# First pair of last-group down-projection tiles on the tensor engine, taken out of the loop and interleaved around the arrival of the last hidden blocks

A Trainium2 kernel in raw Bass, reviewed for correctness before it was run.

## The reference

~~~python
import jax, jax.numpy as jnp
from jax import lax
import numpy as np
D_MODEL = 1024
BATCH = 1
SEQ = 512
DEPTH = 2
DEC_BATCH = 8
DEC_SEQ = 16
PAST_LEN = 256
CHUNK = 64
N_HEADS = 8
HEAD_DIM = 64
ATT_W = N_HEADS * HEAD_DIM
IDX_HEADS = 4
IDX_DIM = 64
TOPK_MAX = 256
CONV_W = 512
CONV_K = 3
D_FF = 2816
Q_BLOCK = 64
ROPE_THETA = 10000.0
EPS = 1e-6
NEG = -1e30
IDX_SCALE = (IDX_DIM ** -0.5) * (IDX_HEADS ** -0.5)
IN_SIZES = (ATT_W, ATT_W, ATT_W, IDX_HEADS * IDX_DIM, IDX_DIM, IDX_HEADS, CONV_W, CONV_W, CONV_W, 2 * D_MODEL)
W_IN_COLS = sum(IN_SIZES)
kernel_name = 'dsa_shortconv_macaron_stream_step'
def rms_norm(x, g):
    xf = x.astype(jnp.float32)
    y = xf * lax.rsqrt(jnp.mean(xf * xf, axis=-1, keepdims=True) + EPS)
    return (y * g.astype(jnp.float32)).astype(x.dtype)
def half_swiglu(x, g, w_up, w_down):
    h = rms_norm(x, g)
    a, b = jnp.split(h @ w_up, 2, axis=-1)
    return x + 0.5 * ((jax.nn.silu(a) * b) @ w_down)
def rope(x, pos):
    half = x.shape[-1] // 2
    freqs = ROPE_THETA ** (-jnp.arange(half, dtype=jnp.float32) / half)
    ang = pos.astype(jnp.float32)[:, None] * freqs[None, :]
    cos = jnp.cos(ang)[:, None, :]
    sin = jnp.sin(ang)[:, None, :]
    xf = x.astype(jnp.float32)
    x1, x2 = xf[..., :half], xf[..., half:]
    return jnp.concatenate([x1 * cos - x2 * sin, x1 * sin + x2 * cos], axis=-1).astype(x.dtype)
def dsa_attend(q, qi, wi, k_all, v_all, ki_all, q_pos, k_pos, top_k):
    B = q.shape[0]
    s_idx = jnp.einsum('bthd,bsd->bths', qi, ki_all).astype(jnp.float32)
    score = jnp.einsum('bths,bth->bts', jax.nn.relu(s_idx), wi.astype(jnp.float32)) * IDX_SCALE
    q_chunk = q_pos // CHUNK
    k_chunk = k_pos // CHUNK
    adm = k_chunk[None, :] <= q_chunk[:, None]
    score = jnp.where(adm[None], score, NEG)
    _, idx = lax.top_k(score, top_k)
    valid = k_chunk[idx] <= q_chunk[None, :, None]
    bidx = jnp.arange(B)[:, None, None]
    k_sel = k_all[bidx, idx]
    v_sel = v_all[bidx, idx]
    logits = jnp.einsum('bthd,btkhd->bhtk', q, k_sel).astype(jnp.float32) * (HEAD_DIM ** -0.5)
    logits = jnp.where(valid[:, None], logits, NEG)
    p = jax.nn.softmax(logits, axis=-1).astype(v_sel.dtype)
    return jnp.einsum('bhtk,btkhd->bthd', p, v_sel)
def sparse_attention(q, qi, wi, k_all, v_all, ki_all, q_pos, k_pos, top_k):
    B, T = q.shape[0], q.shape[1]
    if T <= Q_BLOCK:
        return dsa_attend(q, qi, wi, k_all, v_all, ki_all, q_pos, k_pos, top_k)
    nb = T // Q_BLOCK
    def blk(a):
        return jnp.moveaxis(a.reshape((B, nb, Q_BLOCK) + a.shape[2:]), 1, 0)
    xs = (blk(q), blk(qi), blk(wi), q_pos.reshape(nb, Q_BLOCK))
    out = lax.map(lambda s: dsa_attend(s[0], s[1], s[2], k_all, v_all, ki_all, s[3], k_pos, top_k), xs)
    return jnp.moveaxis(out, 0, 1).reshape(B, T, N_HEADS, HEAD_DIM)
def split_cols(p):
    offs = []
    acc = 0
    for s in IN_SIZES[:-1]:
        acc += s
        offs.append(acc)
    return jnp.split(p, offs, axis=-1)
def layer(x, pos, k_past, v_past, ki_past, conv_past,
          ffn1_norm, ffn1_up, ffn1_down, mix_norm, w_in, conv_w, w_branch, w_out,
          ffn2_norm, ffn2_up, ffn2_down):
    B, T, _ = x.shape
    x = half_swiglu(x, ffn1_norm, ffn1_up, ffn1_down)
    h = rms_norm(x, mix_norm)
    q, k, v, qi, ki, wi, cb, cc, cx, gates = split_cols(h @ w_in)
    q = rope(q.reshape(B, T, N_HEADS, HEAD_DIM), pos)
    k = rope(k.reshape(B, T, N_HEADS, HEAD_DIM), pos)
    v = v.reshape(B, T, N_HEADS, HEAD_DIM)
    qi = rope(qi.reshape(B, T, IDX_HEADS, IDX_DIM), pos)
    ki = rope(ki[:, :, None, :], pos)[:, :, 0, :]
    u = cc * cx
    if k_past is None:
        k_all, v_all, ki_all = k, v, ki
        k_pos = pos
        conv_prev = jnp.zeros((B, CONV_K - 1, CONV_W), u.dtype)
    else:
        k_all = jnp.concatenate([k_past, k], axis=1)
        v_all = jnp.concatenate([v_past, v], axis=1)
        ki_all = jnp.concatenate([ki_past, ki], axis=1)
        k_pos = jnp.arange(k_all.shape[1])
        conv_prev = conv_past
    top_k = min(TOPK_MAX, k_all.shape[1] // 4)
    o_att = sparse_attention(q, qi, wi, k_all, v_all, ki_all, pos, k_pos, top_k).reshape(B, T, ATT_W)
    u_pad = jnp.concatenate([conv_prev, u], axis=1)
    y_conv = conv_w[0] * u_pad[:, 0:T]
    for j in range(1, CONV_K):
        y_conv = y_conv + conv_w[j] * u_pad[:, j:j + T]
    o_conv = cb * y_conv
    y_a = o_att @ w_branch[:ATT_W]
    y_b = o_conv @ w_branch[ATT_W:]
    g_a, g_b = jnp.split(jax.nn.sigmoid(gates), 2, axis=-1)
    x = x + (g_a * y_a + g_b * y_b) @ w_out
    x = half_swiglu(x, ffn2_norm, ffn2_up, ffn2_down)
    return x, k, v, ki, u_pad[:, -(CONV_K - 1):]
def setup_inputs(seed: int = 0) -> dict:
    key = jax.random.key(seed)
    ks = jax.random.split(key, 20)
    f = jnp.float32
    def w(k, shape, fan_in):
        return jax.random.normal(k, shape, f) * (fan_in ** -0.5)
    def gain(k, shape):
        return 1.0 + 0.01 * jax.random.normal(k, shape, f)
    return {
        'x_prompt': jax.random.normal(ks[0], (BATCH, SEQ, D_MODEL), f),
        'x_sample': jax.random.normal(ks[1], (DEC_BATCH, DEC_SEQ, D_MODEL), f),
        'cache_k': jax.random.normal(ks[2], (DEPTH, DEC_BATCH, PAST_LEN, N_HEADS, HEAD_DIM), f),
        'cache_v': jax.random.normal(ks[3], (DEPTH, DEC_BATCH, PAST_LEN, N_HEADS, HEAD_DIM), f),
        'cache_kidx': jax.random.normal(ks[4], (DEPTH, DEC_BATCH, PAST_LEN, IDX_DIM), f),
        'state_conv': jax.random.normal(ks[5], (DEPTH, DEC_BATCH, CONV_K - 1, CONV_W), f),
        'ffn1_norm': gain(ks[6], (DEPTH, D_MODEL)),
        'ffn1_up': w(ks[7], (DEPTH, D_MODEL, 2 * D_FF), D_MODEL),
        'ffn1_down': w(ks[8], (DEPTH, D_FF, D_MODEL), D_FF),
        'mix_norm': gain(ks[9], (DEPTH, D_MODEL)),
        'w_in': w(ks[10], (DEPTH, D_MODEL, W_IN_COLS), D_MODEL),
        'conv_w': w(ks[11], (DEPTH, CONV_K, CONV_W), CONV_K),
        'w_branch': w(ks[12], (DEPTH, ATT_W + CONV_W, D_MODEL), ATT_W),
        'w_out': w(ks[13], (DEPTH, D_MODEL, D_MODEL), D_MODEL),
        'ffn2_norm': gain(ks[14], (DEPTH, D_MODEL)),
        'ffn2_up': w(ks[15], (DEPTH, D_MODEL, 2 * D_FF), D_MODEL),
        'ffn2_down': w(ks[16], (DEPTH, D_FF, D_MODEL), D_FF),
        'final_norm': gain(ks[17], (D_MODEL,)),
    }
def reference(x_prompt, x_sample, cache_k, cache_v, cache_kidx, state_conv,
              ffn1_norm, ffn1_up, ffn1_down, mix_norm, w_in, conv_w, w_branch, w_out,
              ffn2_norm, ffn2_up, ffn2_down, final_norm):
    pos_p = jnp.arange(x_prompt.shape[1])
    pos_s = cache_k.shape[2] + jnp.arange(x_sample.shape[1])
    xp, xs = x_prompt, x_sample
    kp, vp, kip, cp = [], [], [], []
    kss, vss, kis, cs = [], [], [], []
    for i in range(DEPTH):
        wts = (ffn1_norm[i], ffn1_up[i], ffn1_down[i], mix_norm[i], w_in[i], conv_w[i],
               w_branch[i], w_out[i], ffn2_norm[i], ffn2_up[i], ffn2_down[i])
        xp, k1, v1, ki1, c1 = layer(xp, pos_p, None, None, None, None, *wts)
        xs, k2, v2, ki2, c2 = layer(xs, pos_s, cache_k[i], cache_v[i], cache_kidx[i], state_conv[i], *wts)
        kp.append(k1); vp.append(v1); kip.append(ki1); cp.append(c1)
        kss.append(k2); vss.append(v2); kis.append(ki2); cs.append(c2)
    y_prompt = rms_norm(xp, final_norm)
    y_sample = rms_norm(xs, final_norm)
    return (y_prompt, y_sample,
            jnp.stack(kp), jnp.stack(vp), jnp.stack(kip), jnp.stack(cp),
            jnp.stack(kss), jnp.stack(vss), jnp.stack(kis), jnp.stack(cs))
_drawn_inputs = setup_inputs
def setup_inputs(seed=0):
    import zlib
    import numpy as np
    out = dict(_drawn_inputs(seed))
    spreads = {}
    factors = {'ffn1_norm': 4.025,
     'ffn2_norm': 51.784,
     'final_norm': 188.797,
     'mix_norm': 3.648,
     'cache_k': 3.185,
     'cache_v': 4.357}
    for name, (base, spread) in spreads.items():
        noise = np.random.default_rng([zlib.crc32(name.encode()), seed]).standard_normal(out[name].shape)
        drawn = base * np.exp(spread * noise) if base else spread * noise
        out[name] = __import__('jax').numpy.asarray(drawn.astype(out[name].dtype))
    for name, factor in factors.items():
        out[name] = (out[name] * factor).astype(out[name].dtype)
    return out
~~~

## The kernel before

This version passed the check below.

Parts that the change does not touch are left out, as marked.

~~~python
from contextlib import ExitStack
import numpy as np
import concourse.bass as bass
from concourse import mybir
D_MODEL, SEQ, DEPTH, STREAMS, NEW, PAST = 1024, 512, 2, 8, 16, 256
HEADS, HD, ATT_W = 8, 64, 512
IDX_HEADS, CONV_W, D_FF = 4, 512, 2816
EPS = 1e-6
TOP_PROMPT = min(256, SEQ // 4)
TOP_STREAM = min(256, (PAST + NEW) // 4)
P = 128
T = SEQ + STREAMS * NEW
KEYS = PAST + NEW
HALF = T // 2
KB = D_MODEL // P
TT = T // P
FB = D_FF // P
GROUPS = [6, 6, 6, 4]
AB = ATT_W // P
CB = CONV_W // P
PLAIN = 3
SPLIT_GROUPS = 3
HIDDEN = list(range(6)) + [6 * g + i for g in range(1, SPLIT_GROUPS) for i in (0, 3, 1, 4, 2, 5)] + list(range(6 * SPLIT_GROUPS, FB))
JOBS = [("up", p) for p in range(PLAIN, 7)] + [("down", d) for d in range(KB // 2)]
# ... lines 25 to 27 left out
NJ = len(JOBS)
UPS, DOWNS = FB - PLAIN, SPLIT_GROUPS * KB // 2
assert NJ % 2 and UPS + DOWNS == NJ
LAST = GROUPS[SPLIT_GROUPS]
LAST_AT = FB - LAST
GROUP_AT = [sum(2 * n + KB for n in GROUPS[:g]) for g in range(len(GROUPS) + 1)]
WAITING = tuple(6 * g for g in range(1, SPLIT_GROUPS + 1))
# ... lines 35 to 56 left out
FFN_WEIGHTS = 2 * FB + KB * len(GROUPS)
FFN_TILES = 2 * PLAIN + KB
FFN_RES = 2 * PLAIN + KB
Q_AT, V_AT = 3, 3 + 2 * AB + 1
PROJ = V_AT + KB // 2 + 3 * CB
PROJ_RES = 3 + 2 * AB + 1 + 3 * CB
MIX_TILES = PROJ + 3 * KB + KB
FFN1_AT, MIX_AT, FFN2_AT = 0, FFN_TILES, FFN_TILES + MIX_TILES
GATE_AT = MIX_AT + PROJ
OUT_AT = GATE_AT + 3 * KB
WEIGHTS = 2 * FFN_WEIGHTS + MIX_TILES
TILES = 2 * FFN_TILES + MIX_TILES
MIX_RES, GATE_RES = FFN_RES, FFN_RES + PROJ_RES
OUT_RES, FFN2_RES = GATE_RES + 2 * KB, GATE_RES + 3 * KB
RESULTS = FFN2_RES + FFN_RES
ALL_TILES = DEPTH * WEIGHTS
NEG = -1e30
TAKEN = -3.0e38
MASK = -float(2 ** 100)
IDX_UNITS = [(t, h) for t in (3, 2, 1) for h in range(IDX_HEADS)] + [(4, h) for h in range(IDX_HEADS)]
IDX_COLS = {1: 2 * P, 2: 3 * P, 3: 4 * P, 4: PAST + P}
SLOTS = IDX_COLS[4] + (-TOP_STREAM) % 8
ROUNDS = {1: TOP_PROMPT // 8, 2: TOP_PROMPT // 8, 3: TOP_PROMPT // 8, 4: (TOP_STREAM + 7) // 8}
NROUNDS = max(ROUNDS.values())
ATT_UNITS, ITEMS = [], []
# ... lines 82 to 87 left out
NU, NI, PAIRS = len(ATT_UNITS), len(ITEMS), HEADS // 2
ITEM_OF = [i for i, units in enumerate(ITEMS) for _ in units]
PROMPT_BEFORE = [sum(k == "prompt" for k, _, _ in ATT_UNITS[:u]) for u in range(NU)]
CONV_AT, CONV_RES = GATE_AT - 3 * CB, GATE_RES - 3 * CB
assert GATE_AT % 2 == FFN_TILES % 2 == PLAIN * 2 % 2 == TILES % 2 == RESULTS % 2 == MIX_AT % 2 == MIX_RES % 2 == CONV_AT % 2 == CONV_RES % 2 == 0
EARLY_CONV = 6
HALF_TILES = (Q_AT, Q_AT + 1)
UNITS_AFTER = [0, 0, 0, 1, 1, 2, 2, 2]
SPREAD_AFTER = 1
BOTH_TILES = 5
SUM_BEFORE = 5
PART = T // 4
BEFORE_V = 5
LATE_CONV = 3 * CB - EARLY_CONV
ACT_SQUARES = 5
Y_PARTS = [(0, 0, 2), (0, 2, 4)] + [(_j, 0, 4) for _j in range(1, KB - 1)] + [(KB - 1, 0, 2), (KB - 1, 2, 4)]
SUM_ORDER = ((0, 1, 5), (2, 6, 3, 7, 4))
WARM_UP = 3
DOUBLE = 30
PIECES = [[] for _ in range(NU + 3)]
# ... lines 108 to 111 left out
LATE_DEAL = {_t: ((2, 4 if _t == 2 else 3), (4, 5), 5) if _t < 4 else ((1, 2), (3, 4), 3) for _t in range(LATE_CONV)}
LATE_DONE = {_s: _t for _s in range(NU + 3) for _t, _c in PIECES[_s] if _c == KB - 1}
F = mybir.dt.float32
R = mybir.dt.float32r
B16 = mybir.dt.bfloat16
ALU = mybir.AluOpType
ACT = mybir.ActivationFunctionType
AX = mybir.AxisListType.X
def build(nc, wts, x_in, gains_in, cos_in, sin_in, ident_in, bmask_in, convw_in, state_in,
          kcache_in, vcache_in, kidx_in, y_out, k_out, v_out, ki_out, conv_out):
    ctx = ExitStack()
    with ctx:
# ... lines 124 to 215 left out
        G_AT = {"T1": 0, "T3": 1, "T2": 2, "T4": 3}
# ... lines 217 to 243 left out
        lin = [ctx.enter_context(nc.psum_tensor(f"lin{i}", [P, 2, 512], F)) for i in range(2)]
        bank = ctx.enter_context(nc.psum_tensor("bank", [P, 4, 512], F))
# ... lines 246 to 257 left out
        spread_out = bank[:, 0:4, 0:PART]
        def res(slot):
            return lin[slot][:, :, 0:HALF]
        class Signal:
            def __init__(self, name, per_layer, ahead=0):
                self.sem = ctx.enter_context(nc.semaphore(name))
# ... lines 264 to 266 left out
        raw_in = [ctx.enter_context(nc.semaphore(f"raw_in{i}")) for i in range(2)]
        consts_in = ctx.enter_context(nc.semaphore("consts_in"))
        gains_landed = ctx.enter_context(nc.semaphore("gains_landed"))
        x_landed = [ctx.enter_context(nc.semaphore(f"x_landed{j}")) for j in range(KB)]
# ... lines 271 to 307 left out
        first_squares = ctx.enter_context(nc.semaphore("first_squares"))
        more_squares = ctx.enter_context(nc.semaphore("more_squares"))
        gain_in_place = ctx.enter_context(nc.semaphore("gain_in_place"))
# ... lines 311 to 381 left out
        half_left = ctx.enter_context(nc.semaphore("half_left"))
        half_squared = ctx.enter_context(nc.semaphore("half_squared"))
        y_scaled = ctx.enter_context(nc.semaphore("y_scaled"))
        y_stored = ctx.enter_context(nc.semaphore("y_stored"))
        ident_in_place = ctx.enter_context(nc.semaphore("ident_in_place"))
        ones_set = ctx.enter_context(nc.semaphore("ones_set"))
# ... lines 388 to 407 left out
        NCONST = 2
        @block.sync
        def _(sp):
# ... lines 411 to 417 left out
            def load(L, n, weight, after_odd=None, cols=KB * P):
                if after_odd is None:
                    sp.wait_ge(lo_ready.sem, lo_ready.count(L, n - 1))
                else:
                    pair_free(L, after_odd)
# ... lines 423 to 437 left out
            load_job(0, 0, 0)
            def load_ffn(L, f, n0, w0):
                for n in range(2, 2 * PLAIN):
                    load(L, n0 + n, w0 + n)
                q, n1 = f * NJ, n0 + 2 * PLAIN
                for k in range(1, NJ):
                    if k == 1:
                        sp.wait_ge(lo_ready.sem, lo_ready.count(L, n1))
                    load_job(L, q + k, w0)
                for j in range(KB):
# ... lines 448 to 464 left out
        def _(pool):
            def low(L, k, i=0, half=None, tokens=None, alone=False, all_cols=KB * P):
                cols = slice(0, all_cols) if half is None else slice(half * KB * P // 2, (half + 1) * KB * P // 2)
                pool.wait_ge(hi_ready.sem, hi_ready.count(L, k + 1) + 2 * i)
# ... lines 469 to 473 left out
                if half != 0 or alone:
                    ins.then_inc(lo_ready.sem, 1)
            def normalise(L, u):
                n = unit_columns(u)
# ... lines 478 to 510 left out
            def low_strip(L, q, name):
# ... lines 512 to 515 left out
                nc.gpsimd.tensor_tensor(strip_lo[name][:, cols], raw_pair[k % 2][:, block_, cols],
                                        strip_hi[name][:, cols].bitcast(F), ALU.subtract).then_inc(strip_ready[name].sem, 1)
            def ffn(L, f, n0):
                n, q = n0 + 2 * PLAIN, f * NJ
                for k in range(n0, n):
                    low(L, k, tokens=(2, KB)[k] if L == f == 0 and k < 2 else None)
                for k in range(NJ):
# ... lines 523 to 528 left out
                for k in range(KB):
                    low(L, n + k, all_cols=LAST * P)
            for L in range(DEPTH):
                ffn(L, 0, FFN1_AT)
                for k in range(Q_AT + 3):
                    if k in HALF_TILES:
                        low(L, MIX_AT + k, half=0, alone=True)
                    else:
                        low(L, MIX_AT + k)
                with pool.Fori(0, (CONV_AT - MIX_AT - Q_AT - 3) // 2) as i:
                    for k in range(2):
                        low(L, MIX_AT + Q_AT + 3 + k, i)
# ... lines 541 to 578 left out
                low(L, GATE_AT + 3)
                with pool.Fori(0, (FFN2_AT - GATE_AT - 4) // 2) as i:
                    for k in range(2):
                        low(L, GATE_AT + 4 + k, i)
                ffn(L, 1, FFN2_AT)
        @block.tensor
        def _(pe):
            def passes(out, s, c, rhs_hi, rhs_lo, first, last):
                whi, wlo = w_hi[:, s, c * P:(c + 1) * P], w_lo[:, s, c * P:(c + 1) * P]
                for n, (w, a) in enumerate(((whi, rhs_hi), (whi, rhs_lo), (wlo, rhs_hi))):
# ... lines 589 to 591 left out
                return ins
            def linear(L, n, m, s, hi, lo, blocks=KB, before_last=None, out=None, after_block=None, frees_rows=False):
                out = res(s) if out is None else out
                pe.wait_ge(evacuated.sem, evacuated.count(L, m - 1))
                pe.wait_ge(lo_ready.sem, lo_ready.count(L, n + 1))
                for c in range(blocks):
                    if before_last and c == blocks - 1:
                        before_last()
                    ins = passes(out, s, c, hi[:, c, :], lo[:, c, :], c == 0, c == blocks - 1)
                    if after_block:
                        after_block()
                    if frees_rows and c == 3:
                        ins.then_inc(first_rows_free.sem, 1)
                ins.then_inc(tile_done.sem, 1)
            def first_linear(L, n, m, p):
                s = n % 2
                pe.wait_ge(evacuated.sem, evacuated.count(L, m - 1))
                pe.wait_ge(lo_ready.sem, lo_ready.count(L, n + 1))
                for c in range(KB):
                    if c == SUM_BEFORE:
                        sum_squares(L, p)
                    pe.wait_ge(h_ready.sem, h_ready.count(L, (p - 1) * KB + c + 1))
                    ins = passes(res(m % 2), s, c, h_hi[:, c, :], h_lo[:, c, :], c == 0, c == KB - 1)
                ins.then_inc(tile_done.sem, 1)
            def value_tile(L, j):
                n = MIX_AT + V_AT + j
                pe.wait_ge(lo_ready.sem, lo_ready.count(L, n + 1))
                for c in range(2):
                    w = [z[:, n % 2, c * ATT_W:(c + 1) * ATT_W] for z in (w_hi, w_lo)]
                    for t in range(TT):
                        tok = [z[:, 2 * j + c, t * P:(t + 1) * P] for z in (h_hi, h_lo)]
                        for i, (a, b) in enumerate(((0, 0), (0, 1), (1, 0))):
                            ins = nc.tensor.matmul(value_banks[t], tok[a], w[b], start=j == c == i == 0,
                                                   stop=2 * j + c == KB - 1 and i == 2)
                ins.then_inc(tile_done.sem, 1)
            def sum_squares(L, p):
                pe.wait_ge(acc_done.sem, acc_done.count(L, p * KB))
                for g in range(4):
                    ins = nc.tensor.matmul(bank[32 * g:32 * g + 32, 2, 0:PART], ones[:, 0:1].to_broadcast([P, 32]),
                                           acc[:, g * PART:(g + 1) * PART], start=True, stop=True)
                ins.then_inc(sum_done.sem, 1)
            def sum_last_squares():
# ... lines 634 to 655 left out
            def opening_pair():
                def half_products(s, w, a, c, first=False, last=False):
                    for half in range(2):
                        ins = nc.tensor.matmul(lin[s][:, half, 0:HALF], w[:, s, c * P:(c + 1) * P],
# ... lines 660 to 679 left out
                for s in range(2):
                    for c in range(BOTH_TILES, KB) if s else ():
                        half_products(s, w_hi, h_hi, c)
                        half_products(s, w_hi, h_lo, c)
                    pe.wait_ge(lo_ready.sem, lo_ready.count(0, s + 1))
                    for c in range(KB):
                        ins = half_products(s, w_lo, h_hi, c, last=c == KB - 1)
                    ins.then_inc(tile_done.sem, 1)
                    if s == 0:
                        spread_r(0, 0)
            def spread_r(L, p):
                pe.wait_ge(newton.sem, newton.count(L, 5 * p))
                for g in range(4):
                    rows = slice(32 * g, 32 * g + 32)
                    ins = nc.tensor.matmul(bank[:, g, 0:PART], pick[rows, 0:1].to_broadcast([32, P]),
                                           root_inv[rows, :], start=True, stop=True)
                ins.then_inc(spread_done.sem, 1)
            def second_linear(L, n, m, p):
                blocks = iter(range(KB))
                def after_block():
                    if next(blocks) == SPREAD_AFTER:
                        spread_r(L, p)
                linear(L, n, m, n % 2, h_hi, h_lo, out=res(m % 2), after_block=after_block)
            def product(L, q, name):
                f, k = job(q)
# ... lines 705 to 711 left out
                for c in range(blocks):
# ... lines 713 to 725 left out
                    if first_of_group:
                        if name in ("M1", "M2", "M3"):
                            pe.wait_ge(g_ready.sem, g_ready.count(L, f * FB + of_block(group_of_down(k), name != "M1", c) + 1))
                        else:
                            pe.wait_ge(g_sums_ready.sem, g_sums_ready.count(L, 3 * (SPLIT_GROUPS * f + group_of_down(k)) + c + 1))
                    for n, (i, j) in enumerate(((0, 0), (0, 1), (1, 0))):
                        ins = nc.tensor.matmul(out, w[i][:, c * P:(c + 1) * P], a[j],
                                               start=opens and c == n == 0, stop=c == blocks - 1 and n == 2,
                                               skip_group_check=True)
                ins.then_inc(product_done[name].sem, 1)
            def left_free(L, f, k):
# ... lines 737 to 780 left out
            def first_job(L, f, q, m):
                pe.wait_ge(T_ready.sem, T_ready.count(L, 4 * f + 1))
                m6(L, q)
                pe.wait_ge(B_ready.sem, B_ready.count(L, 3 * f + 1))
                m1(L, q)
                pe.wait_ge(T_ready.sem, T_ready.count(L, 4 * f + 2))
                m5(L, q)
                pe.wait_ge(B_ready.sem, B_ready.count(L, 3 * f + 2))
                m2(L, q)
                pe.wait_ge(T_ready.sem, T_ready.count(L, 4 * f + 3))
                m7(L, q)
                m1(L, q + 1)
                pe.wait_ge(T_ready.sem, T_ready.count(L, 4 * f + 4))
                m4(L, q)
                pe.wait_ge(evacuated.sem, evacuated.count(L, m))
                m6(L, q + 1)
                pe.wait_ge(B_ready.sem, B_ready.count(L, 3 * f + 3))
                m3(L, q)
                m2(L, q + 1)
                m7(L, q + 1)
                m5(L, q + 1)
            def jobs(L, f, q, m):
                first_job(L, f, q, m)
                for k in range(2, NJ):
                    m1(L, q + k)
                    m4(L, q + k - 1)
                    m6(L, q + k)
                    m3(L, q + k - 1)
                    m2(L, q + k)
                    m7(L, q + k)
                    m5(L, q + k)
                m4(L, q + NJ - 1)
                pe.wait_ge(g_made.sem, g_made.count(L, ups(f, NJ - 2)))
                m3(L, q + NJ - 1)
            def ffn(L, f, n0, m0):
                q = f * NJ
                if L == f == 0:
                    opening_pair()
                else:
                    first_linear(L, n0, m0, (0, 2)[f])
                    second_linear(L, n0 + 1, m0 + 1, (0, 2)[f])
                for k in range(2, 2 * PLAIN):
                    linear(L, n0 + k, m0 + k, k % 2, h_hi, h_lo, frees_rows=k == 2 * PLAIN - 1)
                n0, m0 = n0 + 2 * PLAIN, m0 + 2 * PLAIN
                jobs(L, f, q, m0)
                with pe.Fori(0, KB // 2) as i:
                    pe.wait_ge(g_ready.sem, g_ready.count(L, f * FB + FB - 2))
                    for s in range(2):
                        pe.wait_ge(evacuated.sem, evacuated.count(L, m0 + s - 1 + 2 * i))
                        pe.wait_ge(lo_ready.sem, lo_ready.count(L, n0 + s + 1 + 2 * i))
                        for c in range(LAST):
                            if s == 0 and c >= LAST - 2:
                                pe.wait_ge(g_ready.sem, g_ready.count(L, f * FB + LAST_AT + c + 1))
                            ins = passes(res(s), s, c, last_hi[c], last_lo[c], c == 0, c == LAST - 1)
                        ins.then_inc(tile_done.sem, 1)
            def idx_unit(L, u):
                t, h = IDX_UNITS[u]
                out = bank[:, u % 4, :]
                if u >= 4:
                    pe.wait_ge(relu_done.sem, relu_done.count(L, u - 3))
                rows = qi_both[:, h, (t - 1) * P:t * P]
                if t < 4:
                    nc.tensor.matmul(out[:, 0:IDX_COLS[t]], rows, ki_hi[:, 0:IDX_COLS[t]], start=True, stop=False)
                    ins = nc.tensor.matmul(out[:, 0:IDX_COLS[t]], rows, ki_lo[:, 0:IDX_COLS[t]],
                                           start=False, stop=True)
                else:
                    pe.wait_ge(qi_placed.sem, qi_placed.count(L, h + 1))
                    for pair in range(4):
                        cols = slice(32 * pair, 32 * pair + 32)
                        nc.tensor.matmul(out[cols, 0:PAST], qi_diag[:, h % 2, cols], ki_cache[:, pair, :],
                                         start=True, stop=True)
                    nc.tensor.matmul(out[:, PAST:PAST + P], rows, ki_hi[:, SEQ:T], start=True, stop=False)
                    ins = nc.tensor.matmul(out[:, PAST:PAST + P], rows, ki_lo[:, SEQ:T], start=False, stop=True)
                ins.then_inc(idx_products.sem, 1)
            def logits(L, u):
                kind, a, h = ATT_UNITS[u]
                if kind == "stream":
                    if u >= 2:
                        pe.wait_ge(max_done.sem, max_done.count(L, u - 1))
                    out = logit_banks[u % 2]
                    pe.wait_ge(q_placed.sem, q_placed.count(L, a + 1))
                    pe.wait_ge(cache_in[a % 2].sem, cache_in[a % 2].count(L, 32 * (a // 2 + 1)))
                    rows = spread[:, a % 2, :, :].rearrange("p h t -> p (h t)")
                    nc.tensor.matmul(out[:, 0:KEYS], rows, s_mask[:, :], start=True, stop=False)
                    for c in range(AB):
                        cols = slice(32 * c, 32 * c + 32)
                        ins = nc.tensor.matmul(out[cols, 0:KEYS], q_diag[:, a % 2, cols],
                                               k_cache[(a + 1) % 2][:, c, :], start=False, stop=True)
                    ins.then_inc(logits_done.sem, 1)
                else:
                    n, pair = unit_columns(u), h // 2
                    pe.wait_ge(max_done.sem, max_done.count(L, u))
                    pe.wait_ge(kq_split.sem, kq_split.count(L, pair + 1))
                    rows = slice(a * P, (a + 1) * P)
                    q, k = (q_hi[pair % 2], q_lo[:, pair, :]), (k_hi[pair % 2], k_lo[:, pair, :])
                    for i, (qi, ki) in enumerate(((0, 0), (1, 0), (0, 1))):
                        for par in range(2):
                            lane = slice(64 * par, 64 * par + 64)
# ... lines 879 to 931 left out
            for _ in range(WARM_UP):
                nc.tensor.matmul(bank[:, 3, :], ones[:, 0:1].to_broadcast([P, P]), ones[:, 0:1].to_broadcast([P, 512]),
                                 start=True, stop=True)
            for L in range(DEPTH):
                ffn(L, 0, FFN1_AT, 0)
# ... lines 937 to 939 left out
                def proj(after_block=None):
                    nonlocal n, m
                    linear(L, n, m, n % 2, h_hi, h_lo, out=res(m % 2), after_block=after_block)
                    n, m = n + 1, m + 1
                def next_unit():
# ... lines 945 to 953 left out
                for part_ in range(2):
                    pe.wait_ge(lo_ready.sem, lo_ready.count(L, n + 1))
                    for c in range(KB // 2):
                        b = KB // 2 * part_ + c
                        if b == KB - 1:
                            pe.wait_ge(swapped.sem, swapped.count(L, 3))
                        ins = passes(res(m % 2), n % 2, c, h_hi[:, b, :], h_lo[:, b, :], b == 0, b == KB - 1)
                    ins.then_inc(tile_done.sem, 1)
                    n += 1
                m += 1
                pe.wait_ge(r_ready.sem, r_ready.count(L, 1))
                for t in range(TT):
                    nc.tensor.matmul(bank[:, 3, t:t + 1], r[0:1, t * P:(t + 1) * P], ones[0:1, 0:1],
                                     start=True, stop=True)
                for t in range(TT):
                    ins = nc.tensor.transpose(bank[:, 2, IDX_HEADS * t:IDX_HEADS * (t + 1)],
# ... lines 970 to 990 left out
                for step in range(NU + 3):
# ... lines 992 to 997 left out
                    def piece(tile, c):
                        n, m = CONV_AT + EARLY_CONV + tile, CONV_RES + EARLY_CONV + tile
                        if c == 0:
                            pe.wait_ge(evacuated.sem, evacuated.count(L, m if tile else m - 1))
                            pe.wait_ge(lo_ready.sem, lo_ready.count(L, n + 1))
                        ins = passes(res(0), n % 2, c, h_hi[:, c, :], h_lo[:, c, :], c == 0, c == KB - 1)
                        if c == KB - 1:
                            ins.then_inc(tile_done.sem, 1)
                    new_tile = bool(PIECES[step]) and PIECES[step][0][1] == 0
                    for tile, c in PIECES[step] if not new_tile else []:
# ... lines 1008 to 1012 left out
                    for tile, c in PIECES[step] if new_tile else []:
                        piece(tile, c)
                with pe.Fori(0, KB // 2) as jj:
                    pe.wait_ge(evacuated.sem, evacuated.count(L, GATE_RES))
                    for j2 in range(2):
                        for s in range(2):
# ... lines 1019 to 1021 left out
                            ring = (3 * j2 + s) % 2
                            pe.wait_ge(lo_ready.sem, lo_ready.count(L, GATE_AT + 1 + 3 * j2 + s + 6 * jj))
                            for c in range(KB):
                                ins = passes(res(s), ring, c, h_hi[:, c, :], h_lo[:, c, :], c == 0, c == KB - 1)
                            ins.then_inc(tile_done.sem, 1)
                        ring = (3 * j2 + 2) % 2
                        pe.wait_ge(o_att_lo.sem, o_att_lo.count(L, AB))
                        pe.wait_ge(lo_ready.sem, lo_ready.count(L, GATE_AT + 3 + 3 * j2 + 6 * jj))
                        pe.wait_ge(mixed.sem, mixed.count(L, 3 * j2 + 6 * jj))
                        for part_ in range(2):
                            for c in range(AB):
                                b = part_ * AB + c
                                ins = passes(bank[:, 2 * part_:2 * part_ + 2, 0:HALF], ring, b,
                                             g_hi[:, b, :], g_lo[:, b, :], c == 0, c == AB - 1)
                        ins.then_inc(tile_done.sem, 1)
                with pe.Fori(0, KB // 2) as i:
                    pe.wait_ge(m_ready.sem, m_ready.count(L, KB - 1))
                    def last_sum():
# ... lines 1040 to 1047 left out
        def _(act):
            def split(L, k, i=0, step=2, cols=KB * P):
                s = k % 2
                act.wait_ge(tile_done.sem, L * TILES + (k - 1) + (step * i))
                act.wait_ge(raw_in[s], L * (8 * TILES) + 16 * (k // 2 + 1) + (8 * step) * i)
                nc.scalar.activation(w_hi[:, s, 0:cols], w_raw[:, s, 0:cols], ACT.Copy).then_inc(hi_ready.sem, 1)
# ... lines 1054 to 1065 left out
            def root(L, p):
                act.wait_ge(mean_done.sem, mean_done.count(L, p))
                nc.scalar.activation(root_, mean, ACT.Sqrt).then_inc(root_done.sem, 1)
            def closing(L, n0, m0, p, next_q=None, cols=KB * P):
                for j in range(KB):
                    more = (L, p) != (DEPTH - 1, 3) or j + 2 < KB
                    if j < KB - 1 and more and not (j == 0 and p == 2):
                        split(L, n0 + j + 2, cols=cols if j + 2 < KB else KB * P)
                    if (L, p, j) == (DEPTH - 1, 3, KB - 1):
                        nc.scalar.activation(warm, zero, ACT.Sqrt)
                        act.wait_ge(half_left, 1)
                    else:
                        act.wait_ge(evacuated.sem, evacuated.count(L, m0 + j + 1))
                    norm_block(L, p, j)
                    if next_q and j == KB - 4:
                        hi_strip(*next_q, "S1")
                        hi_strip(*next_q, "A22")
                    if next_q and j == KB - 3:
                        hi_strip(*next_q, "S4", early=True)
                if more:
                    split(L, n0 + KB + 1)
                root(L, p)
            def hi_strip(L, q, name, product=None, early=False):
                k = job(q)[1]
                cols = slice(0, width(k))
# ... lines 1091 to 1134 left out
            def silus(L, q):
                f, k = job(q)
                p = JOBS[k][1]
                act.wait_ge(product_done["M2"].sem, product_done["M2"].count(L, q + 1))
                act.wait_ge(g_ready.sem, g_ready.count(L, f * FB + p))
                nc.scalar.activation(g_early(k), left[k % 2], ACT.Silu).then_inc(c1_silu.sem, 1)
                act.wait_ge(c12_out.sem, c12_out.count(L, ups(f, k)))
# ... lines 1142 to 1146 left out
            def keep_g(L, q):
                f, k = job(q)
                p = JOBS[k][1]
                act.wait_ge(g_made.sem, g_made.count(L, ups(f, k)))
                if p >= LAST_AT:
                    slot = p - LAST_AT
                    nc.scalar.activation(last_hi[slot], g_wait[:, :] if waiting(k) else tmp[:, 0, :], ACT.Copy).then_inc(g_hi_done.sem, 1)
                elif half_block(p)[1] == 0:
                    keep_first_half(L, f, p, g_early(k), g_late(k))
# ... lines 1156 to 1175 left out
            def first_job(L, f, q, n, m):
                act.wait_ge(tile_done.sem, tile_done.count(L, n - 1))
                hi_strip(L, q, "S2")
                hi_strip(L, q, "A11")
# ... lines 1180 to 1183 left out
                hi_sums(L, f, "T4")
                act.wait_ge(tile_done.sem, tile_done.count(L, n))
                hi_tokens(L, f, 1)
                hi_strip(L, q, "A12")
# ... lines 1188 to 1214 left out
            def jobs(L, f, q, n, m):
# ... lines 1216 to 1249 left out
                keep_g(L, q + NJ - 1)
            def ffn(L, f, n0, m0):
                q = f * NJ
                for k in range(PLAIN - 1):
                    split(L, n0 + 2 * k + 2)
                    act.wait_ge(evacuated.sem, evacuated.count(L, m0 + 1 + 2 * k))
                    nc.scalar.activation(tmp[:, 1, :], tmp[:, 0, :], ACT.Silu).then_inc(silu_done.sem, 1)
                    split(L, n0 + 2 * k + 3)
                    act.wait_ge(evacuated.sem, evacuated.count(L, m0 + 2 + 2 * k))
                    keep_first_half(L, f, k, tmp[:, 2, 0:HALF], tmp[:, 2, HALF:T])
                hi_sums(L, f, "T1")
# ... lines 1261 to 1371 left out
            for L in range(DEPTH):
# ... lines 1373 to 1379 left out
                def swap_halves():
                    nonlocal turns
                    if turns >= 2:
                        act.wait_ge(roped.sem, roped.count(L, turns - 1))
                    act.wait_ge(tile_done.sem, tile_done.count(L, n + 1))
                    ki = turns == 2
                    src = res(m % 2)
# ... lines 1387 to 1529 left out
        def _(dve):
            def leave(L, n, m, s, out, scaled_by, factor=None):
                dve.wait_ge(tile_done.sem, tile_done.count(L, n + 1))
                if factor is None:
                    ins = nc.vector.tensor_tensor(halves(out), res(s), halves(scaled_by), ALU.mult)
# ... lines 1535 to 1569 left out
            def take_r(L, p):
                dve.wait_ge(spread_done.sem, spread_done.count(L, p))
                nc.vector.tensor_copy(quarters(r[:, :]), spread_out).then_inc(r_ready.sem, 1)
            def closing(L, n0, m0, p, factor, next_q=None):
                arm(3 * L + p)
                dve.wait_ge(armed.sem, armed.count(L, p))
                for j in range(KB):
                    dve.wait_ge(tile_done.sem, tile_done.count(L, n0 + j + 1))
                    if (L, p, j) == (DEPTH - 1, 3, KB - 1):
                        for half, signal in enumerate((half_left, evacuated.sem)):
# ... lines 1580 to 1642 left out
            def c12(L, q):
                f, k = job(q)
                dve.wait_ge(u_one_kept.sem, u_one_kept.count(L, q + 1))
                dve.wait_ge(g_ready.sem, g_ready.count(L, f * FB + JOBS[k][1]))
                dve.wait_ge(product_done["M3"].sem, product_done["M3"].count(L, q + 1))
                nc.vector.tensor_tensor(g_late(k), right[k % 2], u_one[k % 2], ALU.add).then_inc(c12_out.sem, 1)
# ... lines 1649 to 1690 left out
            def lo_first_half(L, f, p, early, late):
                c = half_block(p)[2]
                nc.vector.tensor_tensor(g_sums[c][:, G_AT["T1"], :], late, early, ALU.subtract)
                dve.wait_ge(g_hi_done.sem, g_hi_done.count(L, f * FB + p + 1))
                nc.vector.tensor_tensor(b11_lo[c], early, b11_hi[c].bitcast(F), ALU.subtract).then_inc(g_ready.sem, 1)
            def add_second_half(L, q):
                f, k = job(q)
# ... lines 1698 to 1702 left out
                dve.wait_ge(g_made.sem, g_made.count(L, ups(f, k)))
                dve.wait_ge(g_ready.sem, g_ready.count(L, f * FB + first + 1))
                nc.vector.tensor_tensor(t2, late, t1, ALU.subtract).then_inc(g_summed.sem, 1)
                nc.vector.tensor_tensor(t3, late, t3, ALU.subtract)
                dve.wait_ge(g_summed.sem, g_summed.count(L, 2 * n + 1))
                nc.vector.tensor_tensor(t4, early, t2, ALU.subtract).then_inc(g_summed.sem, 1)
            def lo_pair(L, q):
                f, k = job(q)
                p = JOBS[k][1]
                c = half_block(p)[2]
                dve.wait_ge(g_hi_done.sem, g_hi_done.count(L, f * FB + p + 1))
                nc.vector.tensor_tensor(pair_lo[c], halves(tmp[:, 0, :]), pair_hi[c].bitcast(F),
                                        ALU.subtract).then_inc(g_ready.sem, 1)
            def lo_g_sums(L, q):
                f, k = job(q)
# ... lines 1718 to 1724 left out
            def lo_g(L, q):
# ... lines 1726 to 1728 left out
                if p >= LAST_AT:
                    slot = p - LAST_AT
                    dve.wait_ge(g_hi_done.sem, g_hi_done.count(L, f * FB + p + 1))
                    nc.vector.tensor_tensor(last_lo[slot], src, last_hi[slot].bitcast(F), ALU.subtract).then_inc(g_ready.sem, 1)
                elif second_half(k):
                    lo_pair(L, q)
# ... lines 1735 to 1872 left out
            def lo_sums(L, f, name):
                k = ("T1", "T2", "T3", "T4").index(name)
                dve.wait_ge(T_hi_done.sem, T_hi_done.count(L, 4 * f + k + 1))
                nc.vector.tensor_tensor(T_lo[name][:, :, :], T_sum[name][:, :, :], T_hi[name][:, :, :].bitcast(F),
                                        ALU.subtract).then_inc(T_ready.sem, 1)
            def ffn(L, f, n0, m0):
                q = f * NJ
                take_r(L, (0, 2)[f])
# ... lines 1881 to 1884 left out
                for k in range(PLAIN - 1):
# ... lines 1886 to 1900 left out
                    if k == 1:
                        add_tokens(L, f, "T3")
                        add_tokens(L, f, "T4")
                    dve.wait_ge(evacuated.sem, evacuated.count(L, m0 + 2 * k + 2))
                    lo_first_half(L, f, k, tmp[:, 2, 0:HALF], tmp[:, 2, HALF:T])
                    if k == 1:
# ... lines 1907 to 2073 left out
            for L in range(DEPTH):
# ... lines 2075 to 2151 left out
                n += KB // 2
                dve.wait_ge(tile_done.sem, tile_done.count(L, n))
                for t in range(TT):
                    ins = nc.vector.tensor_scalar(v_sb[:, t, :], value_banks[t], r_tok[:, t:t + 1], None, ALU.mult)
# ... lines 2156 to 2159 left out
                def conv_result(n, m, s):
# ... lines 2161 to 2167 left out
                    elif what == 1:
                        dve.wait_ge(tile_done.sem, tile_done.count(L, n + 1))
                        dve.wait_ge(evacuated.sem, evacuated.count(L, m))
                        nc.vector.tensor_tensor(halves(tmp[:, 1, :]), res(s), halves(tmp[:, 0, :]),
# ... lines 2172 to 2224 left out
                with dve.Fori(0, KB // 2) as jj:
                    for j2 in range(2):
                        for s in range(2):
                            leave(L, GATE_AT + 3 * j2 + s + 6 * jj, 0, s, tmp[:, s, :], r[:, :])
                        dve.wait_ge(gate_done.sem, gate_done.count(L, 2 * j2 + 2 + 4 * jj))
                        dve.wait_ge(tile_done.sem, tile_done.count(L, GATE_AT + 3 * j2 + 3 + 6 * jj))
                        nc.vector.tensor_tensor(halves(tmp[:, 0, :]), bank[:, 0:2, 0:HALF], halves(tmp[:, 0, :]),
                                                ALU.mult).then_inc(mixed.sem, 1)
# ... lines 2233 to 2251 left out
def kernel(x_prompt, x_sample, cache_k, cache_v, cache_kidx, state_conv, ffn1_norm, ffn1_up, ffn1_down,
# ... lines 2253 to 2314 left out
    pos = np.concatenate([np.arange(SEQ), np.tile(PAST + np.arange(NEW), STREAMS)]).astype(f32)
    angle = (pos[None, :] * freqs[:, None]).astype(f32).astype(np.float64)
    cos = np.tile(np.cos(angle), (4, 1)).astype(f32)
    sin = np.tile(np.concatenate([-np.sin(angle), np.sin(angle)]), (2, 1)).astype(f32)
# ... lines 2319 to 2340 left out
    for name, v_ in arrays.items():
        maps[name] = np.ascontiguousarray(v_)
        args.append(nc.dram_tensor(name, v_.shape, F, kind="ExternalInput").ap())
    for name, shape in outs.items():
        args.append(nc.dram_tensor(name, shape, F, kind="ExternalOutput").ap())
# ... lines 2346 to 2359 left out
~~~

## The change

At the end of each feed-forward the tensor engine waits for the last hidden blocks before it can finish the first down tile. The change peels the first pair of tiles out of the `pe.Fori`. It runs blocks 0 to 2 of both tiles as each block becomes ready, then waits once for the last block and finishes both tiles. The remaining three pairs keep the old loop, with no waits on `g_ready`.

~~~diff
--- before.py
+++ after.py
@@ -822,16 +822,24 @@
                 for k in range(2, 2 * PLAIN):
                     linear(L, n0 + k, m0 + k, k % 2, h_hi, h_lo, frees_rows=k == 2 * PLAIN - 1)
                 n0, m0 = n0 + 2 * PLAIN, m0 + 2 * PLAIN
                 jobs(L, f, q, m0)
-                with pe.Fori(0, KB // 2) as i:
-                    pe.wait_ge(g_ready.sem, g_ready.count(L, f * FB + FB - 2))
+                for s in range(2):
+                    pe.wait_ge(evacuated.sem, evacuated.count(L, m0 + s - 1))
+                    pe.wait_ge(lo_ready.sem, lo_ready.count(L, n0 + s + 1))
+                    for c in range(LAST - 1):
+                        if s == 0:
+                            pe.wait_ge(g_ready.sem, g_ready.count(L, f * FB + LAST_AT + c + 1))
+                        passes(res(s), s, c, last_hi[c], last_lo[c], c == 0, False)
+                pe.wait_ge(g_ready.sem, g_ready.count(L, f * FB + FB))
+                for s in range(2):
+                    passes(res(s), s, LAST - 1, last_hi[LAST - 1], last_lo[LAST - 1], False, True).then_inc(tile_done.sem, 1)
+                n0, m0 = n0 + 2, m0 + 2
+                with pe.Fori(0, KB // 2 - 1) as i:
                     for s in range(2):
                         pe.wait_ge(evacuated.sem, evacuated.count(L, m0 + s - 1 + 2 * i))
                         pe.wait_ge(lo_ready.sem, lo_ready.count(L, n0 + s + 1 + 2 * i))
                         for c in range(LAST):
-                            if s == 0 and c >= LAST - 2:
-                                pe.wait_ge(g_ready.sem, g_ready.count(L, f * FB + LAST_AT + c + 1))
                             ins = passes(res(s), s, c, last_hi[c], last_lo[c], c == 0, c == LAST - 1)
                         ins.then_inc(tile_done.sem, 1)
             def idx_unit(L, u):
                 t, h = IDX_UNITS[u]
~~~

## The check

The check is the build for the chip, then a run in the instruction-level simulator with its race detector on. The run must end, and the outputs must be finite and agree with the reference within bounds. The ways it can end:

A. it passes
B. a data race: two accesses to the same memory (SBUF, PSUM or DRAM) that nothing orders, a PSUM bank conflict among them
C. a semaphore race: a wait that different increments can meet, or an increment or clear that is not ordered with a wait and can change what the wait sees
D. deadlock or hang: instructions wait on each other for ever, whether the build finds the cycle, the simulator stops, or the run times out
E. NaN or inf turns up in an output or on the way
F. wrong values: finite, but they differ from the reference by more than the check allows
G. a read of memory that was never written or still holds another tile's data, or an access out of bounds
H. the build refuses the kernel: no space, an operand or instruction that the hardware rules do not allow, or a check of the builder such as low-precision accumulation
I. the chip stops the program with an error

## The review, before the run

Only the PE stream changes. What matters is what the old waits protected and whether the PE now demands anything too early.

**PSUM `lin[0]`.** The old loop first waited for `f * FB + FB - 2`. The new code writes `res(0)` once `f * FB + LAST_AT + 1` is met, which is FB-3. Before that, `jobs` ends with `pe.wait_ge(g_made.sem, g_made.count(L, ups(f, NJ - 2)))`. NJ is 31. The last jobs are the ups for p = 19, 20, 21 (k = 28, 29, 30), taking the hidden part of `JOBS` to follow the visible pattern. `c12` for p = 20 waits for `g_ready` of 20, which is FB-2, before g of p = 20 can be made. The `g_made` wait therefore already implies FB-2, and `lin[0]` is written no earlier in effect.

**PSUM `lin[1]`.** This place deserves the least trust. The old code wrote `res(1)` only after FB; now it does so after FB-1, while ACT and DVE still read `left[0]` and `right[0]` of the last job. The definitions of these banks are not shown. By FB-1, p = 20 (parity 1) has been fully consumed, so only parity-0 banks could clash.

`first_job` gives evidence on where they lie. Before its wait for `evacuated.count(L, m)`, which frees `lin[1]`, it already runs M6, M1, M5, M2, M7 and M4 of the even job. Those banks cannot be in `lin[1]`. M3 alone runs later. The sum `right[k % 2] + u_one[k % 2]` and the late place of M3 fit M3 accumulating onto the bank M5 opened. `assert NJ % 2` makes the last job even, consistent with this. If M3 opened its own bank inside `lin[1]`, the new order would race with `c12`.

**Deadlock.** The PE now wants `lo_ready` of tile n0+1 before tile n0 is done. The split of tile k waits for `tile_done` of k-1, so the split of n0+1 needs only tiles through n0-1. ACT `closing` starts at `n0 + j + 2`, so tiles n0 and n0+1 must be split before it, and before any wait on the result of n0. The ordinary form of `load` waits for `lo_ready` of n-1, which for n0+1 is n0; its `pair_free` form depends on jobs that have already been issued. Pool `low` takes the tiles in order after `hi_ready`. No cycle is visible. `g_ready` of FB depends on M3 of job 30, issued earlier.

**Counts.** `tile_done` gets 2 increments from the peeled pair and 2 × 3 from the loop, 8 in all as before, and in tile order. After `n0, m0 = n0 + 2, m0 + 2`, iteration i waits for `m0 + s - 1 + 2 * i` and `n0 + s + 1 + 2 * i`, the old values for i+1. The peeled waits equal the old ones at i = 0. `evacuated` of m0 was already awaited in `first_job`.

**Hidden blocks.** Slot c is p = 18 + c, and the wait is for 19 + c. The `g_ready` increments shown are all on DVE, and `c12` forces the order of p = 18 to 21. `last_hi` is covered through `g_hi_done`. Tile s = 1 needs no wait of its own, because s = 0 has already waited for FB-1. Dropping the waits inside the loop is safe, since the PE has waited for FB.

**Accumulation.** The Trainium skill's PSUM page says a start clears the written bits only in its own bank and quadrants. `lin[0]` and `lin[1]` are separate tensors, so opening the second group does not disturb the first. `value_tile` already keeps five groups open without `skip_group_check`. Block 0 starts each group, block 3 stops it, and the order of sums per tile is unchanged.

**Slots and return value.** n0 is even, so weight slot s matches the tile. `passes` returns its last instruction, so `.then_inc` lands on the final matmul of each tile.

Chances: A 86, B 7, C 1, D 3, E 0.5, F 1, G 0.5, H 1, I 0.
Forecast: A.

## The result

The version passed the check. It also gave the right result on a Trainium2 chip.

## Which parts matter

Each of these was run through the same check:

- the change without its part at lines 826 to 827 (from `with pe.Fori(0, KB // 2) as i:`) of the kernel before: read memory that it had not written, or went out of bounds ("RuntimeError: Attempt to read data for sbuf tensor g_lo_53 (id: 10) accessed memory that's potentially conflicting with /   - g_sums_lo1_148 (line 126, ")
- the change without its part at lines 832 to 833 (from `if s == 0 and c >= LAST - 2:`) of the kernel before: passed the check

## Why

The evidence that decides most is the pair of runs with a part left out. When the old head of the loop stayed (the full `pe.Fori` with its one wait for `FB - 2`) and the inner waits were gone, nothing in the loop waited for the last two hidden blocks. FB is 22 and LAST is 4, so a wait for 20 covers slots 0 and 1 only. That run stopped on a read of `g_lo_53`, in memory the simulator still held to conflict with `g_sums_lo1_148`. Some wait on the last two hidden blocks is therefore needed. The message also says that memory of `g_lo_53` can conflict with `g_sums_lo1_148`; the lines that lay out both are left out.

The peeled code supplies them. Slot c waits for `f * FB + LAST_AT + c + 1`, that is 19, 20 and 21 for slots 0 to 2. `pe.wait_ge(g_ready.sem, g_ready.count(L, f * FB + FB))` gives 22 before slot 3. Only the s = 0 pass waits in the first part, and s = 1 follows in the same stream. A count one lower at slot 3 could let the PE read that slot before DVE writes it; for slots 0 and 1 the `g_made` wait at the end of `jobs` already implies 20, if the review's reading of the job order holds. That exact slip is not run, but the failed run has the same kind of missing order.

The second run kept the old inner waits inside the shortened loop and passed. They are redundant: the PE has already waited for 22 when the loop starts.

**Deadlock.** The PE now waits for the low weights of tile n0+1 before it signals tile n0. In `split`, tile k waits for a `tile_done` count of k-1. For n0+1 that is n0, which the tiles up to n0-1 satisfy. Two weight slots exactly hold the two open tiles. Opening three would hang: the split of n0+2 needs tile n0 finished, while the PE would wait for that weight before finishing n0 (not run).

**Counts.** The peeled pair gives two `tile_done` increments and three trips give six, so there are KB = 8 as before. After `n0, m0 = n0 + 2, m0 + 2`, the loop's first wait is for the old m0 + 1 in `evacuated`, which is the first peeled result leaving `lin[0]`. Without that shift the PE could overwrite `lin[0]` before DVE had read it (not run).

**PSUM.** `lin[0]` and `lin[1]` are separate tensors of two banks each. The Trainium skill's PSUM page says a start clears written bits only in its own bank and quadrants, so two open groups do not disturb each other. Each tile starts at block 0, stops at block 3, and keeps its order of additions.

`res(1)` is now written after 21 instead of after 22, so the write can fall while the last job's `left` and `right` are still being read. `first_job` issues several products before its wait for `evacuated.count(L, m)`, which suggests those banks lie outside `lin[1]`. Their definitions are left out, so the printed code alone does not settle this. The clean run with the race detector on does not show where the banks lie, but it found no unordered access to them in that run.

The runs do not say which slot or trip failed in the first left-out version, nor how much time the change saves.

## On a chip

The version also gave the right result on a Trainium2 chip, so the usual open question is answered for that run. Engine timing can differ between runs, and the Trainium skill's PSUM page says a bank collision can return wrong data without raising an error near the edge of the overlap. A single good run is therefore support rather than proof that the earlier write to `lin[1]` never meets a reader of the same bank.

## The review in hindsight

The forecast was right. The deciding steps were the counts. Slot c is p = 18 + c with a wait for 19 + c, followed by a wait for FB. The split of n0+1 needs only tiles through n0-1. The shifted loop then repeats the old `evacuated` and `lo_ready` waits for i+1. The remark that dropping the waits inside the loop is safe, "since the PE has waited for FB", is borne out by the version itself, which drops them and passed; the second left-out run shows that keeping them does not change the verdict.

The review named `lin[1]` as the least trusted place and argued from the order of products in `first_job`. That was an inference about banks defined in lines left out, and it was marked as one; the clean run supports it. The first left-out run adds that the missed waits showed up there as a refused read of memory in conflict with `g_sums_lo1_148`, a conflict which the printed lines do not reveal. No real flaw is visible.

## What to carry to other kernels

When the first trips of a loop are peeled, check that the peeled part carries every wait the loop loses, up to the last count. Here, dropping the loop's inner waits without the peeled code read memory that still conflicted with another tensor. Here the same waits inside the remaining loop were redundant, because the same engine had already waited for the final count, and the version without them passed; elsewhere, check that the waits are in one engine's stream and that the semaphore is not cleared in between. When two tiles are left open at once, check in the code that there are as many weight slots, and that no producer needs the first tile finished before the second can start.
